# A change to a kernel

A Trainium2 kernel in Tile. Each change is traced through the code before it is run; then its result is given, and at the end why.

## The reference

~~~python
import numpy as np
def setup_inputs():
    batch, seq_len, in_dim, out_dim = 16, 2048, 256, 256
    rank = 16
    return {
        "x": np.random.randn(batch, seq_len, in_dim).astype(np.float32),
        "W": np.random.randn(in_dim, out_dim).astype(np.float32) * 0.02,
        "lora_A": np.random.randn(in_dim, rank).astype(np.float32) * 0.02,
        "lora_B": np.random.randn(rank, out_dim).astype(np.float32) * 0.02,
        "lora_E": np.random.randn(rank).astype(np.float32),
        "scale": np.float32(1.0),
    }
def reference(x: np.ndarray, W: np.ndarray, lora_A: np.ndarray, lora_B: np.ndarray,
              lora_E: np.ndarray, scale: float) -> np.ndarray:
    batch, seq_len, in_dim = x.shape
    out_dim = W.shape[1]
    x_flat = x.reshape(-1, in_dim)
    y = x_flat @ W
    lora_out = x_flat @ lora_A
    lora_out = lora_out * lora_E
    lora_out = lora_out @ lora_B
    y = y + scale * lora_out
    return y.reshape(batch, seq_len, out_dim).astype(np.float32)
import numpy as _np_drawn
_drawn = setup_inputs
def setup_inputs():
    _np_drawn.random.seed(8457646)
    return _drawn()
~~~

## The kernel

This version passes the check below.

~~~python
import concourse.bass as bass
import concourse.tile as tile
from concourse import mybir
PLAN = [48, 32, 48, 32, 48, 48]
PIECES = {0: [24, 24], 2: [24, 24]}
SLOTS = [48, 48, 48, 32]
LEAD = 4
AFTER = {1: [4, 5]}
HOLD, IDLE = 0, 7
ISSUE_LOAD, ISSUE_STORE = {5: 20}, {3: 30}
S, G = 8, 4
P = 128
FP32 = mybir.dt.float32
BF16 = mybir.dt.bfloat16
class Count:
    def __init__(self, nc, name):
        self.sem = nc.alloc_semaphore(name)
        self.total = 0
    def by(self, ins, n=1):
        self.total += n
        ins.then_inc(self.sem, n)
        return self.total
def kernel_body(tc, x, W, lora_A, lora_B, lora_E, scale, out):
    nc = tc.nc
    x_flat = x.flatten_outer_dims()
    out_flat = out.flatten_outer_dims()
    N, K = x_flat.shape
    M = out_flat.shape[1]
    R = lora_B.shape[0]
    KC = K // P
    assert K == M and sum(PLAN) * P == N
    starts = [sum(PLAN[:i]) * P for i in range(len(PLAN))]
    steps = [(i, r) for i, b in enumerate(PLAN) for r in range(0, b, S)]
    NS = len(steps)
    assert NS % 2 == 0
    def rows_of(flat, i):
        b, r0 = PLAN[i], starts[i]
        return flat[r0:r0 + b * P, :].rearrange("(p b) k -> p b k", b=b)
    def sbuf(name, shape, dt):
        return nc.alloc_sbuf_tensor(name, shape, dt).ap()
    def psum(name, shape, dt):
        return nc.alloc_psum_tensor(name, shape, dt).ap()
    slots = [sbuf(f"xy{s}", [P, rows, K], FP32) for s, rows in enumerate(SLOTS)]
    a_sb = sbuf("a_sb", [P, KC, R], FP32)
    e_sb = sbuf("e_sb", [R, 1], FP32)
    w_sb = sbuf("w_sb", [P, KC, M], FP32)
    b_sb = sbuf("b_sb", [R, M], FP32)
    b_bf = sbuf("b_bf", [R, M], BF16)
    ate = sbuf("ate", [R, KC, P], BF16)
    weff = sbuf("weff", [P, KC, M], BF16)
    ident = sbuf("ident", [P, P], FP32)
    xb = [sbuf(f"xb{k}", [P, S, K], BF16) for k in range(2)]
    words = [t[:, :, :].rearrange("p s k -> p (s k)").bitcast(FP32).rearrange("p (s w) -> p s w", s=S) for t in xb]
    xt = [sbuf(f"xt{k}", [P, S, P], FP32) for k in range(2)]
    pairs = [t[:, :, :].rearrange("p s t -> p (s t)").bitcast(BF16).rearrange("p (s t c) -> p s t c", s=S, c=KC) for t in xt]
    ps_xt = [psum(f"psum_xt{k}", [P, S, P], FP32) for k in range(2)]
    ps_y = [psum(f"psum_y{k}", [P, G, M], FP32) for k in range(2)]
    ps_at = ps_xt[1][:R, :KC, :]
    ps_aeb = ps_xt[1][:, S // 2:, :].rearrange("p s t -> p (s t)").rearrange("p (c m) -> p c m", c=KC)
    s_w, s_a, s_b, s_e = (Count(nc, f"s_{k}") for k in "wabe")
    pieces = {}
    for i, b in enumerate(PLAN):
        parts = PIECES.get(i, [b])
        pieces[i] = [(sum(parts[:j]), n) for j, n in enumerate(parts)]
    s_ld = {(i, r): Count(nc, f"s_ld{i}_{r}") for i in pieces for r, n in pieces[i]}
    s_st = [Count(nc, f"s_st{i}") for i in range(len(PLAN))]
    s_id, s_set, s_v, s_t, s_m, s_y = (
        Count(nc, k) for k in ("s_id", "s_set", "s_v", "s_t", "s_m", "s_y"))
    go = nc.alloc_semaphore("go")
    can_m = nc.alloc_semaphore("can_m")
    can_t = [nc.alloc_semaphore(f"can_t{k}") for k in range(2)]
    can_y = [[nc.alloc_semaphore(f"can_y{h}_{k}") for k in range(2)] for h in range(S // G)]
    def slot(i):
        return slots[i % LEAD][:, :PLAN[i], :]
    opening = []
    def transfer(queue, count, **aps):
        ins = queue.dma_start(**aps)
        for names in opening:
            names.add(ins.ins.name)
        count.by(ins, 16)
    def load(i):
        for r, n in pieces[i]:
            transfer(nc.sync, s_ld[i, r], out=slot(i)[:, r:r + n, :], in_=rows_of(x_flat, i)[:, r:r + n, :])
    def store(i):
        transfer(nc.sync, s_st[i], out=rows_of(out_flat, i), in_=slot(i))
    def spent(engine, count):
        engine.wait_ge(count.sem, count.total).then_inc(count.sem, -count.total)
    def take(sem):
        nc.tensor.wait_ge(sem, 1).then_inc(sem, -1)
    opening.append(tc.info.no_tile_sem_insts)
    transfer(nc.sync, s_w, out=w_sb, in_=W.rearrange("(p c) m -> p c m", c=KC))
    transfer(nc.scalar, s_a, out=a_sb, in_=lora_A.rearrange("(p c) r -> p c r", c=KC))
    transfer(nc.scalar, s_b, out=b_sb, in_=lora_B)
    transfer(nc.scalar, s_e, out=e_sb, in_=lora_E[:, None])
    for i in range(LEAD):
        load(i)
    opening.clear()
    tc.close()
    tc.compile()
    s_id.by(nc.gpsimd.memset(ident, 0.0))
    nc.gpsimd.wait_ge(s_id.sem, 1)
    s_id.by(nc.gpsimd.affine_select(
        out=ident, in_=ident, compare_op=mybir.AluOpType.not_equal, fill=1.0, base=0,
        pattern=[[-1, P]], channel_multiplier=1))
    def rounded(t):
        i, r = steps[t]
        if (i, r) in s_ld:
            nc.vector.wait_ge(s_ld[i, r].sem, 16)
        if t == NS // 2 + 2:
            for _ in range(10):
                nc.vector.engine_nop()
            nc.vector.wait_ge(s_st[HOLD].sem, 16)
            nc.vector.sem_inc(go, 1)
        nc.vector.tensor_copy(out=xb[t % 2], in_=slot(i)[:, r:r + S, :]).then_inc(can_t[t % 2], 1)
    def copied(t):
        nc.vector.wait_ge(s_t.sem, t + 1)
        nc.vector.tensor_copy(out=xt[t % 2], in_=ps_xt[t % 2]).then_inc(can_m, 1)
    nc.vector.wait_ge(s_b.sem, 16)
    s_v.by(nc.vector.tensor_copy(out=b_bf, in_=b_sb))
    nc.tensor.wait_ge(s_a.sem, 16)
    nc.tensor.wait_ge(s_id.sem, 2)
    for c in range(KC):
        at_done = nc.tensor.transpose(ps_at[:, c, :], a_sb[:, c, :], ident)
    s_set.by(at_done)
    nc.vector.wait_ge(s_e.sem, 16)
    nc.vector.wait_ge(s_set.sem, 1)
    s_v.by(nc.vector.tensor_scalar(
        out=ate, in0=ps_at, scalar1=e_sb, scalar2=float(scale),
        op0=mybir.AluOpType.mult, op1=mybir.AluOpType.mult))
    nc.tensor.wait_ge(s_v.sem, 2)
    for c in range(KC):
        aeb_done = nc.tensor.matmul(ps_aeb[:, c, :], ate[:, c, :], b_bf, start=True, stop=True)
    s_set.by(aeb_done)
    nc.vector.wait_ge(s_w.sem, 16)
    nc.vector.wait_ge(s_set.sem, 2)
    s_v.by(nc.vector.tensor_add(out=weff, in0=w_sb, in1=ps_aeb))
    rounded(0)
    rounded(1)
    for t in range(NS):
        copied(t)
        if t + 2 < NS:
            rounded(t + 2)
    nc.vector.sem_inc(can_t[NS % 2], 1)
    nc.vector.sem_inc(go, 1)
    def transposed(k):
        nc.tensor.wait_ge(can_t[k], 1)
        for j in range(S):
            done = nc.tensor.transpose(ps_xt[k][:, j, :], words[k][:, j, :], ident)
            if j == 1:
                done.then_inc(can_t[k], -1)
        done.then_inc(s_t.sem, 1)
    def multiplied(k):
        take(can_m)
        for h in range(S // G):
            nc.tensor.wait_ge(can_y[h][k], 1)
            for j in range(G):
                for c in range(KC):
                    done = nc.tensor.matmul(
                        ps_y[h][:, j, :], pairs[k][:, h * G + j, :, c], weff[:, c, :],
                        start=(c == 0), stop=(c == KC - 1))
                if j == 0:
                    done.then_inc(can_y[h][k], -1)
            done.then_inc(s_m.sem, 1)
    transposed(0)
    nc.tensor.wait_ge(s_v.sem, 3)
    wide = w_sb[:, :, :].rearrange("p c m -> p (c m)")
    with nc.tensor.Fori(0, 2):
        with nc.tensor.Fori(0, NS // 4):
            for k in range(2):
                transposed(1 - k)
                multiplied(k)
        take(go)
        nc.tensor.wait_ge(can_y[0][0], 1)
        for _ in range(IDLE):
            nc.tensor.matmul(ps_y[0][:, :2, :].rearrange("p g m -> p (g m)"), ident, wide, start=True, stop=True)
    s_t.total, s_m.total = NS + 1, NS * S // G
    for h in range(S // G):
        nc.scalar.sem_inc(can_y[h][0], 1)
    n = 0
    for i, r in [(i, r + g) for i, r in steps for g in range(0, S, G)]:
        n += 1
        nc.scalar.wait_ge(s_m.sem, n)
        t, h = divmod(n - 1, S // G)
        y = nc.scalar.copy(out=slot(i)[:, r:r + G, :], in_=ps_y[h])
        free = can_y[h][(t + 1) % 2]
        if r + G < PLAN[i]:
            y.then_inc(free, 1)
        else:
            done = s_y.by(y)
            if n < s_m.total:
                nc.scalar.wait_ge(s_y.sem, done)
                nc.scalar.sem_inc(free, 1)
            nc.sync.wait_ge(s_y.sem, done)
            if i in ISSUE_STORE:
                nc.sync.wait_ge(s_t.sem, ISSUE_STORE[i])
            store(i)
            for later in AFTER.get(i, []):
                nc.sync.wait_ge(s_st[later - LEAD].sem, 16)
                if later in ISSUE_LOAD:
                    nc.sync.wait_ge(s_t.sem, ISSUE_LOAD[later])
                load(later)
    for count in [s_a, s_id]:
        spent(nc.tensor, count)
    spent(nc.tensor, s_v)
    for count in [s_b, s_e, s_w, s_set] + list(s_ld.values()):
        spent(nc.vector, count)
    spent(nc.scalar, s_m)
    nc.tensor.wait_ge(can_y[0][NS % 2], 1).then_inc(can_y[0][NS % 2], -1)
    for count in [s_y, s_t] + s_st:
        spent(nc.sync, count)
_INS = ['x', 'W', 'lora_A', 'lora_B', 'lora_E', 'scale']
_OUTS = [((16, 2048, 256), 'float32')]
_NUMBERS = {'scale': 1.0}
def kernel(**inputs):
    import numpy as _np
    import concourse.bacc as _bacc
    import concourse.tile as _tile
    from concourse import mybir as _mybir
    from concourse.bass_utils import run_bass_kernel_spmd as _run
    nc = _bacc.Bacc("TRN2", target_bir_lowering=False, num_devices=1)
    arrays, args = {}, []
    for name in _INS:
        if name in _NUMBERS:
            args.append(_NUMBERS[name])
            continue
        a = _np.ascontiguousarray(inputs[name])
        if a.dtype.kind in "iu":
            a = a.astype(_np.int64)
        arrays[f"in_{name}_dram"] = a
        args.append(nc.dram_tensor(f"in_{name}_dram", a.shape, _mybir.dt.from_np(a.dtype), kind="ExternalInput").ap())
    for i, (shape, dtype) in enumerate(_OUTS):
        dt = _mybir.dt.from_np(_np.dtype(dtype))
        args.append(nc.dram_tensor(f"out_{i}_dram", shape, dt, kind="ExternalOutput").ap())
    with _tile.TileContext(nc) as tc:
        kernel_body(tc, *args)
    r = _run(nc, [arrays], core_ids=[0])
    got = tuple(r.results[0][f"out_{i}_dram"] for i in range(len(_OUTS)))
    return got[0]
~~~

## The check

Each version is built for the chip and then run in the instruction-level simulator with its race detector on. The run must end, and the outputs must be finite and agree with the reference within bounds. A version can fail by a data race, a semaphore race, a deadlock, NaN or inf, wrong values, a read of memory that it has not written, or a refusal by the build. The simulator fills memory that was never written with NaN and refuses most reads of bytes that still belong to an earlier tile. Tile gives a tile its slot at its first write; tiles of one tag take their slots in the order in which the code first writes them, while other ready work may be reordered; a deadlock over slots is found when the kernel is built. The race detector takes semaphore waits and drains, with what follows from them, as order. Queue order serves between TensorE's matmuls and transposes, except in the row-tile case below; on another engine it does not order a compute instruction's write after an earlier compute instruction's read, whatever the distance. It also counts as data races, when nothing orders them, two engines on one PSUM bank and 32-partition quadrant, reads included; two matmuls from different row tiles of one tiling mode into one bank and quadrant; and two Pool instructions in which different Q7 cores both read or both write the same 16 partitions, the cores being counted from each operand's start partition. A wait on an engine's compute instruction covers its earlier compute instructions. Most reads of SBUF or PSUM bytes last written under another tensor's name are refused, padding included.

## Change 1, to the kernel above

~~~diff
--- before.py
+++ after.py
@@ -1,13 +1,13 @@
 import concourse.bass as bass
 import concourse.tile as tile
 from concourse import mybir
-PLAN = [48, 32, 48, 32, 48, 48]
-PIECES = {0: [24, 24], 2: [24, 24]}
-SLOTS = [48, 48, 48, 32]
-LEAD = 4
-AFTER = {1: [4, 5]}
-HOLD, IDLE = 0, 7
-ISSUE_LOAD, ISSUE_STORE = {5: 20}, {3: 30}
+PLAN = [56, 56, 48, 48, 48]
+PIECES = {0: [16, 16, 24], 1: [16, 16, 24], 2: [24, 24], 3: [24, 24], 4: [24, 24]}
+SLOTS = [56, 56, 48]
+LEAD = 3
+AFTER = {1: [3, 4]}
+HOLD, SPEND, IDLE = 0, 4, 5
+ISSUE_LOAD, ISSUE_STORE = {4: 20}, {3: 29}
 S, G = 8, 4
 P = 128
 FP32 = mybir.dt.float32
@@ -48,6 +48,7 @@
     b_bf = sbuf("b_bf", [R, M], BF16)
     ate = sbuf("ate", [R, KC, P], BF16)
     weff = sbuf("weff", [P, KC, M], BF16)
+    spare = sbuf("spare", [P, 2 * S, K], BF16)
     ident = sbuf("ident", [P, P], FP32)
     xb = [sbuf(f"xb{k}", [P, S, K], BF16) for k in range(2)]
     words = [t[:, :, :].rearrange("p s k -> p (s k)").bitcast(FP32).rearrange("p (s w) -> p s w", s=S) for t in xb]
@@ -66,7 +67,7 @@
     s_st = [Count(nc, f"s_st{i}") for i in range(len(PLAN))]
     s_id, s_set, s_v, s_t, s_m, s_y = (
         Count(nc, k) for k in ("s_id", "s_set", "s_v", "s_t", "s_m", "s_y"))
-    go = nc.alloc_semaphore("go")
+    go, tick = (nc.alloc_semaphore(k) for k in ("go", "tick"))
     can_m = nc.alloc_semaphore("can_m")
     can_t = [nc.alloc_semaphore(f"can_t{k}") for k in range(2)]
     can_y = [[nc.alloc_semaphore(f"can_y{h}_{k}") for k in range(2)] for h in range(S // G)]
@@ -92,11 +93,12 @@
     transfer(nc.scalar, s_a, out=a_sb, in_=lora_A.rearrange("(p c) r -> p c r", c=KC))
     transfer(nc.scalar, s_b, out=b_sb, in_=lora_B)
     transfer(nc.scalar, s_e, out=e_sb, in_=lora_E[:, None])
-    for i in range(LEAD):
-        load(i)
+    load(0)
     opening.clear()
     tc.close()
     tc.compile()
+    for i in range(1, LEAD):
+        load(i)
     s_id.by(nc.gpsimd.memset(ident, 0.0))
     nc.gpsimd.wait_ge(s_id.sem, 1)
     s_id.by(nc.gpsimd.affine_select(
@@ -110,6 +112,9 @@
             for _ in range(10):
                 nc.vector.engine_nop()
             nc.vector.wait_ge(s_st[HOLD].sem, 16)
+            for _ in range(SPEND):
+                nc.vector.tensor_copy(out=spare, in_=slot(i)[:, r:r + 2 * S, :]).then_inc(tick, 1)
+                nc.vector.wait_ge(tick, 1).then_inc(tick, -1)
             nc.vector.sem_inc(go, 1)
         nc.vector.tensor_copy(out=xb[t % 2], in_=slot(i)[:, r:r + S, :]).then_inc(can_t[t % 2], 1)
     def copied(t):
~~~

### Trace

1. Hunks in order.
 - Constants: `PLAN` becomes 56, 56, 48, 48, 48. `PIECES` now lists every block, `SLOTS` has three slots, `LEAD` is 3, `AFTER` is `{1: [3, 4]}`, `SPEND` is new, and `IDLE`, `ISSUE_LOAD` and `ISSUE_STORE` move.
 - `spare`: a new SBUF tensor [128, 16, 256] in BF16.
 - `tick`: a new semaphore beside `go`.
 - Opening loads: only `load(0)` stays before `tc.close()`. Loads 1 and 2 move after `tc.compile()`, still on `nc.sync`.
 - `rounded`: at `t == NS // 2 + 2`, four copies into `spare`, each with `tick` +1 and a wait that takes it back.

2. Shapes. The sum is 56+56+48+48+48 = 256, and 256 * 128 = 32768 = N, so the assert holds. Steps per block are 7, 7, 6, 6, 6, so NS = 32, which is even and divisible by 4. Step ranges: block 0 is t 0-6, block 1 is 7-13, block 2 is 14-19, block 3 is 20-25, block 4 is 26-31. The PE loops run 2 * 8 * 2 = 32 multiplies, as before.

3. Space. Slots take 56+56+48 = 160 rows of 1 KiB, against 176 before. `spare` adds 16 * 256 * 2 = 8 KiB per partition. The total falls by 8 KiB. Semaphores: `s_ld` grows from 8 to 12, `s_st` falls from 6 to 5, and `tick` adds one, giving 36 in all, well below the 256 that the Trainium skill's overview gives.

4. Slot mapping. `slots[i % LEAD][:, :PLAN[i], :]`: block 3 uses slot 0 (48 of 56 rows), block 4 uses slot 1 (48 of 56), block 2 uses slot 2 (48 of 48). All fit.

5. Does each piece have a wait before its rows are read? Pieces of 16, 16, 24 start at 0, 16, 32; pieces of 24, 24 start at 0, 24. All starts are multiples of 8, so `if (i, r) in s_ld` meets each one: block 0 at t = 0, 2, 4; block 2 at t = 14 and 17; block 4 at t = 26 and 29. Each piece has its own semaphore and waits for the full 16, so a DMA's partial increments cannot satisfy another's wait. The closing `spent(nc.vector, count)` runs on the engine that did those waits.

6. Moved loads. Loads 1 and 2 are issued raw on `nc.sync` after `tc.compile()`, the same way `store` and the later loads are. `opening.clear()` has emptied the list, so `transfer` only adds the count. Slots 1 and 2 have no earlier writer. On the sync queue they stand before the sync waits of the ACT section, which is written further down. Nothing blocks them.

7. Slot reuse. After `store(1)`, sync waits `s_st[0]` and issues load 3 into slot 0, then waits `s_st[1]` and `s_t >= 20` and issues load 4 into slot 1. Each load follows the full completion of the store that read that slot. Vector's reads of the old rows precede through `can_t`, PE, `s_m`, the ACT copy and `s_y` before that store. Ordered.

8. Could the sync queue lock up? Its order up to the closing waits, with W's load first and each store behind its own `s_y` wait, is: loads 0-2, store 0, store 1, wait st0, load 3, wait st1, wait `s_t >= 20`, load 4, store 2, wait `s_t >= 29`, store 3, store 4.
 - `s_t` = 20 needs step 19 transposed, hence `rounded(19)`, which reads block 2, loaded at the start. It also needs `go`, which needs store 0, already issued.
 - `s_t` = 29 needs step 28 rounded, which is block 4 rows 16-23 in piece 0; load 4 was issued earlier.
 - Block 3 from t = 20 needs load 3, issued before the `s_t >= 20` wait. No cycle.

9. The middle of the PE loop. After 16 multiplies, PE has transposed steps 0 to 16, so `s_t` = 17. Vector's `copied(16)` waits for 17, then `rounded(18)` runs the NOPs, waits `s_st[0]`, does the four copies and increments `go`. PE's `take(go)` is thereby met. `can_y[0][0] >= 1` comes from ACT's first half of t = 15 (block 2, rows 8-11, not the last rows), so the direct `y.then_inc(free, 1)` applies. The five idle matmuls then write `ps_y[0]` after ACT has read it. Fewer of them changes no order. Transpose 17 follows, then `copied(17)` and `rounded(19)`.

10. Bounds and contents of the new reads. At t = 18, i = 2 and r = (18 - 14) * 8 = 32, so `slot(i)[:, r:r + 2 * S, :]` is rows 32 to 47 of a 48-row slot: exactly the end, inside. Those rows belong to piece (2, 24), rows 24-47, which Vector waited for at t = 17. So the bytes are written and finite, under the name `xy2`.

11. Could ACT already be overwriting rows 32-47? ACT writes them for t = 18 and 19, after PE multiplies those steps, which needs `rounded(18)` and `rounded(19)`. Both stand later on Vector and signal `can_t`; a wait on that instruction covers Vector's earlier reads. No write-after-read fault. The copies are FP32 to BF16, SBUF to SBUF, of equal shape [128, 16, 256], legal for VectorE.

12. `spare` is written four times and never read. Are the writes ordered? Each copy does `.then_inc(tick, 1)`, and `wait_ge(tick, 1).then_inc(tick, -1)` stands before the next. The Trainium skill on PSUM says an increment attached to an engine instruction fires on its completion, so copy 2 starts after copy 1 has landed.

13. Can `tick` be met by a different increment? Value: 0, copy 1 makes 1, the wait passes and takes it to 0, copy 2 makes 1, and so on; after four it is 0. The next copy stands behind the wait on the same in-order queue, so only one increment is ever outstanding. No other engine touches `tick`. Balanced at the end.

14. The tail. `can_t[0]` gets its extra increment, PE's thirty-third transpose meets `s_t.total` = 33, and n = 64 = 32 * 2 meets `s_m`. The second `go` follows `copied(31)`, after PE's first take. Sync clears `s_st[0]` after waiting `s_t` = 33, which follows Vector's wait on it at t = 18. Closed.

15. Weighing. Every reshaped block fits its slot, every reused slot waits for its store, and the queue has an acyclic order. The riskiest new access is the four copies of rows 32-47 into `spare`. Their source is covered by the `s_ld[2, 24]` wait and their repeated writes by the `tick` wait. A small doubt remains over how the semaphore detector treats a decrement and the next increment on one engine. The forecast is a pass.

Verdict before the run: it passes the check (chance of passing: 88 in 100).

### Result

The version passed the check.

## Why change 1 passed

A near version failed with a data race:

~~~text
RaceCondition: Single-core race (core 0)
WRITE(spare) without proper synchronization with prior op WRITE(spare) which is DVE instruction #49, but this WRITE is only synchronized with DVE instructions through #35.
Prior Instruction I-186 : DVE TensorCopy wait:S[s_st0]>=16 out=[dt.bfloat16@spare_set:[[4096, 128], [1, 4096]]] in=[dt.float32@xy2_set+8192:[[12288, 128], [1, 4096]]] 
Current Instruction I-187 : DVE TensorCopy out=[dt.bfloat16@spare_set:[[4096, 128], [1, 4096]]] in=[dt.float32@xy2_set+8192:[[12288, 128], [1, 4096]]] 
~~~

From that version to this one:

~~~diff
--- before.py
+++ after.py
@@ -68,5 +68,5 @@
     s_id, s_set, s_v, s_t, s_m, s_y = (
         Count(nc, k) for k in ("s_id", "s_set", "s_v", "s_t", "s_m", "s_y"))
-    go = nc.alloc_semaphore("go")
+    go, tick = (nc.alloc_semaphore(k) for k in ("go", "tick"))
     can_m = nc.alloc_semaphore("can_m")
     can_t = [nc.alloc_semaphore(f"can_t{k}") for k in range(2)]
@@ -114,5 +114,6 @@
             nc.vector.wait_ge(s_st[HOLD].sem, 16)
             for _ in range(SPEND):
-                nc.vector.tensor_copy(out=spare, in_=slot(i)[:, r:r + 2 * S, :])
+                nc.vector.tensor_copy(out=spare, in_=slot(i)[:, r:r + 2 * S, :]).then_inc(tick, 1)
+                nc.vector.wait_ge(tick, 1).then_inc(tick, -1)
             nc.vector.sem_inc(go, 1)
         nc.vector.tensor_copy(out=xb[t % 2], in_=slot(i)[:, r:r + S, :]).then_inc(can_t[t % 2], 1)
~~~

The place most likely to break is the loop of four copies in `rounded(18)`. Each writes all of `spare`, on one engine, so only a wait or a drain between them can impose order. The rule comes from the check and the message: semaphore waits and drains count as order, while queue order serves between TensorE's matmuls and transposes, except in the row-tile case, and not between these VectorE writes.

The near version had the bare `nc.vector.tensor_copy(out=spare, ...)`. Its message names the pair: I-187, a WRITE(spare), follows I-186, a WRITE(spare) that is DVE instruction #49, and is synchronized only through #35. I-186 carries the `s_st0` wait, so the pair is the first and second copies.

This version adds `.then_inc(tick, 1)` to each copy and `nc.vector.wait_ge(tick, 1).then_inc(tick, -1)` after it. The Trainium skill's PSUM page says an update attached to an engine instruction fires on its completion, so each later copy starts after the earlier write has landed. `tick` runs 0, 1, 0 four times, with one increment outstanding at most.

The source holds too: offset 8192 in `xy2` is 32 * 256, so rows 32 to 47 of 48, already awaited at t = 17. Whether the unordered writes would harm a chip is not run; nothing reads `spare`.

The trace in hindsight. The forecast was right. Steps 12 and 13 decided it: each copy is followed by a wait on its own `tick` increment, and the count returns to 0. Step 10 gave rows 32 to 47, which the near run's offset of 8192 confirms. Recounted: 36 semaphores, 160 slot rows against 176, 33 transposes, 64 half-steps. The result settles step 15's doubt over "a decrement and the next increment on one engine": the simulator accepts this pattern. No step rested on left-out lines.

To carry over. When a change adds repeated VectorE writes to one buffer, even one that nothing reads, check that before the next write the engine passes an explicit drain or a wait on a semaphore that covers the earlier write. Where it is a wait, count that semaphore through the loop so that no wait can be met by another increment.
